# A change to a kernel

A Trainium2 kernel in raw Bass. Each change is traced through the code before it is run; then its result is given, and at the end why.

## The inputs

From the reference program:

~~~python
D_MODEL = 1024
BATCH = 1
SEQ = 512
DEPTH = 1
HEAD_DIM = 64
A_HEADS = 6
A_BRANCHES = ((128, 1), (512, 4), (2048, 16))
B_HEADS = 4
B_KEY_DIM = 32
B_VAL_DIM = 64
B_GATE_RANK = 16
B_GATE_TAU = 16.0
B_CHUNK = 16
C_HEADS = 6
C_BLOCK = 256
C_TOPK = 3
C_QCHUNK = 16
REL_BUCKETS = 32
REL_MAX_DIST = 2048
D_FF = 4 * D_MODEL
EPS = 1e-6
NEG_INF = -1e30
A_WIDTH = A_HEADS * HEAD_DIM
B_QK = B_HEADS * B_KEY_DIM
B_WIDTH = B_HEADS * B_VAL_DIM
C_WIDTH = C_HEADS * HEAD_DIM
MIX_WIDTH = A_WIDTH + B_WIDTH + C_WIDTH
IN_SIZES = (A_WIDTH, A_WIDTH, A_WIDTH, B_QK, B_QK, B_WIDTH, B_WIDTH, B_GATE_RANK, C_WIDTH, C_WIDTH, C_WIDTH)
IN_WIDTH = sum(IN_SIZES)
D_RNN = 1280
RNN_BLOCK = 64
N_RNN_BLOCKS = D_RNN // RNN_BLOCK
CONV_WIDTH = 4
LRU_C = 8.0
N_HEADS_MLA = 16
QK_NOPE = 64
QK_ROPE = 32
V_HEAD = 64
Q_LORA = 384
KV_LORA = 256
ROPE_THETA = 10000.0
Q_BLOCK = 128
D_FF_2 = 2816
FFN_CONV = 3
D_IN = D_RNN + Q_LORA + KV_LORA + QK_ROPE + 2 * D_MODEL
def setup_inputs(seed=0):
    out = dict(first_inputs(seed))
    for name, value in second_inputs(seed + 1).items():
        if name != "x":
            out[name + "_2"] = value
    return out
def setup_inputs(seed=0):
    import zlib
    import numpy as np
    out = dict(_drawn_inputs(seed))
    spreads = {}
    factors = {'norm1_w': 3.622,
     'gla_b_a': 4.137,
     'gla_norm_w': 8.0,
     'norm2_w': 3.366,
     'final_norm_w': 2.829,
     'b_ada_2': 3.409,
     'norm1_g_2': 8.0,
     'conv_b_2': 7.486,
     'b_gate_a_2': 64.0,
     'b_gate_x_2': 64.0,
     'q_norm_g_2': 8.0,
     'w_uq_2': 3.319,
     'kv_norm_g_2': 8.0,
     'norm2_g_2': 8.0,
     'ffn_conv_b_2': 33.593,
     'final_g_2': 7.708}
    for name, (base, spread) in spreads.items():
        noise = np.random.default_rng([zlib.crc32(name.encode()), seed]).standard_normal(out[name].shape)
        drawn = base * np.exp(spread * noise) if base else spread * noise
        out[name] = __import__('jax').numpy.asarray(drawn.astype(out[name].dtype))
    for name, factor in factors.items():
        out[name] = (out[name] * factor).astype(out[name].dtype)
    return out
~~~

## The kernel

This version passes the check below. Parts that the changes do not touch are left out, as marked.

~~~python
import math
from contextlib import ExitStack
import numpy as np
import concourse.bass as bass
from concourse import mybir
F32 = mybir.dt.float32
F32R = mybir.dt.float32r
I32 = mybir.dt.int32
ACT = mybir.ActivationFunctionType
ALU = mybir.AluOpType
AX_X = mybir.AxisListType.X
ds = bass.ds
P = 128
SEQ = 512
D_MODEL = 1024
KT = D_MODEL // P
TB = SEQ // P
# ... lines 18 to 20 left out
HEAD_DIM = 64
A_HEADS = C_HEADS = 6
A_BRANCHES = ((128, 1), (512, 4), (2048, 16))
B_HEADS, B_KEY, B_VAL, B_RANK, B_TAU = 4, 32, 64, 16, 16.0
REL_BUCKETS, REL_MAX_DIST = 32, 2048
A_W, C_W, B_QK, B_W = A_HEADS * HEAD_DIM, C_HEADS * HEAD_DIM, B_HEADS * B_KEY, B_HEADS * B_VAL
COL_AQ, COL_AK, COL_AV = 0, A_W, 2 * A_W
COL_B = 3 * A_W
COL_CQ = COL_B + 2 * B_QK + 2 * B_W + B_RANK
COL_CK, COL_CV = COL_CQ + C_W, COL_CQ + 2 * C_W
NB_B = 7
# ... lines 32 to 37 stand in the diff
CHUNK = 32
CHUNKS = SEQ // CHUNK
FF_GROUPS = 4 * D_MODEL // D_MODEL
ADA_COLS = 6 * D_MODEL // KT
X_PARTS = 4
ADA_DEEP = 4
ADA_LATE = 7
D_RNN, RNN_BLOCK, CONV_W, LRU_C = 1280, 64, 4, 8.0
RT = D_RNN // P
LOG_TERMS = tuple(range(17, 0, -2))
N_MLA, NOPE, ROPE, VH, Q_LORA, KV_LORA = 16, 64, 32, 64, 384, 256
QKD = NOPE + ROPE
# ... lines 50 to 54 left out
LAG = 4
# ... lines 56 to 66 left out
VEC = {}
# ... lines 68 to 70 left out
    VEC_ROWS.append((_at, sum(n for _, n in _g)))
    for _name, _n in _g:
        VEC[_name] = _at
        _at += _n
N_VEC = _at
C_IDENT, C_STRIP = 0, P
SUM_ROWS = P // GLA_GROUP
SUM_GROUPS = SUM_ROWS // B_HEADS
C_HEADSUM = C_STRIP + SEQ
# ... lines 80 to 82 left out
def shape_constants():
# ... lines 84 to 95 left out
    scale = math.sqrt(HEAD_DIM)
# ... lines 97 to 121 left out
class Steps:
    def __init__(self, eng, sem):
        self.eng, self.sem, self.before, self.k, self.at, self.inside = eng, sem, 0, 0, 0, False
# ... lines 125 to 127 left out
        self.k, self.at, self.per, self.inside = 0, per * i, per, True
    def leave(self, rounds):
        assert self.k == self.per, (self.k, self.per)
        self.before, self.k, self.at, self.inside = self.before + self.per * rounds, 0, 0, False
    def done(self, ins):
        self.k += 1
        ins.then_inc(self.sem, 1)
        self.eng.wait_ge(self.sem, self.at + (self.before + self.k))
# ... lines 136 to 140 left out
        self.n0, self.b0, self.nb, self.ks = Phase.slots, Phase.blocks, nb, ks
        Phase.slots += nb * len(ks)
        Phase.blocks += nb * counted
    def slot(self, n):
        return (self.n0 + n) % 2
    def bank(self, b):
        return (self.b0 + b) % 2
def hybrid_stack(nc, io, out):
    Phase.slots = Phase.blocks = 0
    ctx = ExitStack()
    with ctx:
        sems = {}
        def S(name):
            if name not in sems:
                sems[name] = ctx.enter_context(nc.semaphore(name))
            return sems[name]
# ... lines 157 to 165 left out
        xT = keep("xT", [P, KT, SEQ])
        actH_at = top[0]
        actH = keep("actH", [P, KT, SEQ], F32R)
        actL_at = top[0]
        actL = keep("actL", [P, KT, SEQ], F32R)
# ... lines 171 to 176 left out
        rtok = keep("rtok", [P, 6, TB])
        vec = keep("vec", [P, N_VEC])
# ... lines 179 to 183 left out
        rstd = keep("rstd", [P, SEQ])
        T_at = top[0]
        T = [keep(f"T{i}", [P, SEQ]) for i in range(6)]
        R = top[0]
        END = nc.sbuf_usable_end
        ident = const[:, C_IDENT:C_IDENT + P]
        strip = const[:, C_STRIP:C_STRIP + SEQ]
        def headsum(u):
            at = C_HEADSUM + SUM_ROWS - B_HEADS * (u + 1)
            return const[:, at:at + SUM_ROWS]
        epsc = const[:, C_EPS:C_EPS + 1]
        def region(specs, start=R):
            made, at = [], start
# ... lines 197 to 201 left out
        bT, qT, kT, Vt, oTok, oSq, Z, gqk, gpre, gQp, gKc, gkTok, gvTok, gskew, gband, gbandT = region([
# ... lines 203 to 225 left out
        xn, vrows, onehot, maskt, relb, tabs, wa2 = region([
# ... lines 227 to 252 left out
        ps = ctx.enter_context(nc.psum_tensor("ps", [P, 8, SEQ], F32))
# ... lines 254 to 257 left out
        gB = Phase(NB_B)
        gQK = Phase(4 * PAIRS // 2)
        gV = Phase(PAIRS)
# ... lines 261 to 282 left out
        s_mm = S("block_multiplied")
        s_ev = S("block_evacuated")
        def wcols(name, rows0, kts):
            return io[name][rows0:rows0 + kts * P, :].rearrange("(k p) c -> p k c", p=P)
# ... lines 287 to 289 left out
        for ph, dmas in ([(gB, 1), (gQK, 1), (gV, 1), (gOut, 3)] + [(g, 1) for pair in gFF for g in pair]
                         + [(gX, 1), (gGate, 1), (gLat, 1), (gRope, 3), (gPR, 1), (gVal, 1), (gHead, 9), (gPM, 1), (gOut2, 1),
                            (gUp, 1), (gDown, 1)]):
# ... lines 293 to 296 left out
        def landed(ph, j, i=0, per=2):
# ... lines 298 to 300 left out
        norms = [("n1", KT, 1, 1), ("n2", KT, 1, 2), ("n3", KT, 0, 2), ("n4", KT, 1, 2), ("nq", QT, 1, 0),
                 ("nkv", KVT, 1, 0), ("n5", KT, 1, 2), ("n6", KT, 0, 2)]
        def N(name, kind, v):
            if kind in ("mean", "power", "spread"):
                name = {"n3": "n4", "n4": "n3"}.get(name, name)
            apart = kind in ("squared", "added")
            if name == "n4" and apart:
                return S("n4_" + kind), v
# ... lines 309 to 315 stand in the diff
                          "added": (tiles - running) * (running > 0), "started": running == 2,
                          "summed": 1 if running else tiles, "done": tiles * (1 - split)}.get(kind, tiles * split)
        FF_SLOTS = 2 * KT
        block = ctx.enter_context(nc.Block())
        @block.sync
        def _(sp):
            def load(n, slot, pieces):
                if not isinstance(n, int) or n >= 2:
                    sp.wait_ge(s_lo, n - 1)
                for dst, src in pieces:
                    sp.dma_start(dst, src).then_inc(s_raw[slot], 16)
            def stream(ph, per, rounds, piece, first=0):
                def body(i):
                    for j in range(per):
                        slot = ph.slot(first + j)
                        load(per * i + (ph.n0 + first + j), slot, piece(i, j, slot))
                repeat(sp, rounds, body)
            def cols(view, kts, at):
# ... lines 334 to 346 stand in the diff
                if g == 0:
                    continue
                for name, n in names:
                    if name.startswith("ffn_conv_w"):
                        src = io["ffn_conv_w_2"][int(name[-1])]
                    elif name == "conv_w_2":
                        src = io[name].rearrange("k c -> (k c)")
                    else:
# ... lines 355 to 364 stand in the diff
            stream(gB, 1, 1, cols(w_in, KT, lambda i, j: COL_B + P * (NB_B - 1)), first=NB_B - 1)
            bases = (COL_AQ, COL_AK, COL_CQ, COL_CK)
            def qk_load(c, i, j):
                slot = gQK.slot(j)
                load(gQK.n0 + c, slot, [(Wraw[slot][:], w_in[:, :, ds(P * i + bases[j], P)])])
            def v_load(c, i, j):
                slot = gV.slot(j)
                load(gQK.n0 + c, slot, [(Wraw[slot][:], w_in[:, :, ds(P * i + (COL_AV, COL_CV)[j], P)])])
            for c in range(4 * PAIRS // 2):
                if c == 2:
                    sp.wait_ge(S("tab_stored"), 16)
# ... lines 376 to 378 left out
                if c == 11:
                    sp.wait_ge(*G("skewed", TB))
                    sp.dma_start(skew_dram, gskew[:].rearrange("p t h x -> p (t h x)")
                                 ).then_inc(S("gla_skew_stored"), 16)
                    sp.wait_ge(S("gla_skew_stored"), 16)
# ... lines 384 to 390 left out
            def strips(p):
                if p >= 2:
                    sp.wait_ge(S("a_logits"), 2 * TB * (p - 1))
# ... lines 394 to 396 left out
            for v in range(PAIRS):
                if v == 2:
                    sp.wait_ge(S("strips_stored"), 16)
# ... lines 400 to 416 left out
            sp.wait_ge(S("a_low"), PAIRS)
            def ff_group(o):
                for gi in range(2):
                    for half in range(2):
                        ph = gFF[gi][half]
                        def body(q, gi=gi, half=half, ph=ph):
                            for h in range(2):
# ... lines 424 to 431 left out
                                for j in range(2):
                                    e, c = 2 * h + j, 4 * KT * o + 4 * q + (2 * KT * gi + KT * half + 2 * h + j)
                                    if not isinstance(c, int) or c >= ADA_DEEP:
                                        sp.wait_ge(S("ada_used"), c - 2)
# ... lines 436 to 443 left out
            def rnn_gates(t, par):
                if not isinstance(t, int) or t >= 2:
                    sp.wait_ge(S("rnn_gated"), t - 1)
# ... lines 447 to 452 left out
            sp.wait_ge(S("bd_cleared"), 2)
            sp.dma_start(posr[:], io["positions_2"].to_broadcast([P, SEQ])).then_inc(S("reset_loaded"), 16)
# ... lines 455 to 468 left out
            sp.wait_ge(S("rnn_low"), RT)
            sp.dma_start(posb[:], io["positions_2"].to_broadcast([P, SEQ])).then_inc(S("pos_loaded"), 16)
# ... lines 471 to 485 left out
            for p in range(M_PAIRS):
                slot = gHead.slot(p)
                q_even, q_odd, keys = (Wraw[slot][:, a:b, :] for a, b in ((0, QT), (QT, 2 * QT), (2 * QT, KT)))
                at = 2 * QKD * p
# ... lines 490 to 511 left out
            for t in range(TB):
                sp.wait_ge(S(f"rows_scaled{t % 2}"), t // 2 + 1)
                sp.dma_start(y_rows[:, t, :], yrow[:, t, :]).then_inc(S("stored"), 16)
            sp.wait_ge(S("stored"), 16 * TB)
        @block.gpsimd
        def _(pool):
            def low(n, slot, kts=KT):
                pool.wait_ge(s_hi, n + 1)
                nc.gpsimd.tensor_tensor(WL[slot][:, 0:kts, :], Wraw[slot][:, 0:kts, :],
                                        WH[slot][:, 0:kts, :].bitcast(F32), ALU.subtract).then_inc(s_lo, 1)
            def lows(ph, per, rounds, first=0, extra=0):
                def body(i):
                    for j in range(per):
                        low((per + extra) * i + (ph.n0 + first + j), ph.slot(first + j), ph.ks[(first + j) % len(ph.ks)])
                repeat(pool, rounds, body)
            def power(name, at=0):
                pool.wait_ge(*N(name, "mean", 1))
                nc.gpsimd.tensor_tensor(rtok[:, at + 1, :], rtok[:, at, :], half[:], ALU.pow).then_inc(S("norm_power"), 1)
            nc.gpsimd.memset(half[:], -0.5).then_inc(S("half_set"), 1)
            nc.gpsimd.memset(ones[:], 1.0).then_inc(S("ones_set"), 1)
            nc.gpsimd.memset(gqk[:], 0.0).then_inc(S("gla_cleared"), 1)
            nc.gpsimd.memset(gpre[:], 0.0).then_inc(S("gla_cleared"), 1)
# ... lines 534 to 541 stand in the diff
            def a_normalize(p, i):
                n, off = (i + 1) * P, i * (i + 1) // 2 * P
                pool.wait_ge(S("a_recip"), TB * p + i + 1)
                nc.gpsimd.tensor_scalar(LP[:, p % 2, 0, off:off + n], LP[:, p % 2, 0, off:off + n],
                                        astat[:, 2, p % 2, i, 0:1], None, ALU.mult).then_inc(S("a_normed0"), 1)
            for v in range(PAIRS):
                low(gV.n0 + v, gV.slot(v))
# ... lines 549 to 607 left out
        def _(act):
            own = Steps(act, S("scalar_steps"))
            A = nc.scalar.activation
            def high(ph, j, n, loaded, kts=KT):
                act.wait_ge(*loaded)
                if not isinstance(n, int) or n >= 2:
                    act.wait_ge(s_mm, n - 1)
                slot = ph.slot(j)
                A(WH[slot][:, 0:kts, :], Wraw[slot][:, 0:kts, :], ACT.Copy).then_inc(s_hi, 1)
            def highs(ph, per, rounds, first=0):
                def body(i):
                    for j in range(per):
                        high(ph, first + j, per * i + (ph.n0 + first + j), landed(ph, first + j, i, per),
                             ph.ks[(first + j) % len(ph.ks)])
                repeat(act, rounds, body)
            def ff_high(ph, j, o, p, at=0):
                per = FF_SLOTS
                sem, v = landed(ph, j)
                high(ph, j, 2 * FF_SLOTS * o + 2 * p + (ph.n0 + j), (sem, 16 * per * o + 16 * p + v))
            def squares(name, tiles, src):
                for k in range(tiles):
                    if k >= 2:
                        act.wait_ge(*N(name, "summed", k - 1))
                    A(T[k % 2][:], src(k), ACT.Square).then_inc(S("norm_squared"), 1)
            def square(name, k, j, there, at=0, acc=5, weight=None):
                act.wait_ge(*there)
                if not isinstance(k, int) or k >= 3:
                    act.wait_ge(*N(name, "added", k - 2))
                A(T[acc if isinstance(k, int) and k == 0 else at + j][:], xT[:, ds(k, 1), :].rearrange("p a t -> p (a t)"),
                  ACT.Square, **({} if weight is None else {"scale": vec[:, ds(k + VEC[weight], 1)]})
                  ).then_inc(N(name, "squared", 0)[0], 1)
            def root(name, sums, dim, dst=None, bank=2):
                act.wait_ge(*N(name, "summed", sums))
                A((rstd if dst is None else dst)[:], ps[:, bank, :], ACT.Sqrt, bias=epsc, scale=1.0 / dim
                  ).then_inc(S("norm_root"), 1)
            def norm_highs(name, tiles, dsts, shift=None):
                for k in range(tiles):
# ... lines 645 to 662 stand in the diff
            own.done(A(nsp[:, 1, :], vec[:, VEC["lru_param_2"]:VEC["lru_param_2"] + RT], ACT.Abs))
            A(nsp[:, 1, :], nsp[:, 1, :], ACT.Exp, scale=-1.0).then_inc(S("lru_exp"), 1)
            highs(gB, 2, NB_B // 2 - 2, first=4)
            highs(gB, 1, 1, first=NB_B - 1)
            highs(gQK, 2, 1)
            act.wait_ge(s_ev, gB.b0 + NB_B)
# ... lines 669 to 673 left out
            A(gla_decay, T[0][:], ACT.Exp, scale=1.0 / B_TAU).then_inc(S("gla_alpha"), 1)
            act.wait_ge(S("gla_cleared"), 4)
            A(chunked(gpre[:, 0, :])[:, :, 1:], chunked(T[0][:])[:, :, 1:], ACT.Exp, scale=1.0 / B_TAU
              ).then_inc(S("gla_factors"), 1)
            A(chunked(gpre[:, 1, :])[:, :, 0:1], chunked(T[0][:])[:, :, 0:1], ACT.Exp, scale=1.0 / B_TAU
# ... lines 679 to 688 stand in the diff
                    A(gvTok[:, :, e * P:(e + 1) * P], ps[:, 5 + e, :].rearrange("p (t d) -> p t d", d=P), ACT.Copy
                      ).then_inc(S("gla_on_act"), 1)
            def gla_chunk_decay():
                act.wait_ge(*G("prefixed", 1))
                A(gG[:, :, 1:], chunked(gpre[:, 2, :])[:, 1:, CHUNK - 1].unsqueeze(1).to_broadcast([P, B_VAL, CHUNKS - 1]),
                  ACT.Copy).then_inc(S("gla_on_act"), 1)
            def gla_scores_out():
                act.wait_ge(S("gla_summed"), SUM_GROUPS)
                A(T[5][:], ps[:, 2, :], ACT.Copy).then_inc(S("gla_on_act"), 1)
            def gla_keys_out():
                act.wait_ge(*G("keys_turned", 1))
                A(gkTok[:].rearrange("p t d -> p (t d)"), ps[:, 5, :], ACT.Copy).then_inc(S("gla_on_act"), 1)
# ... lines 701 to 706 left out
            def gla_tokens_out():
                act.wait_ge(*G("read_out", 1))
                for h in range(B_HEADS):
                    A(oTok[:, :, h * B_VAL:(h + 1) * B_VAL],
                      ps[:, GLA_BANKS[h], 0:TB * B_VAL].rearrange("p (t v) -> p t v", v=B_VAL), ACT.Copy
                      ).then_inc(S("gla_on_act"), 1)
            for n in range(2 * PAIRS):
                if n + 2 < 2 * PAIRS:
# ... lines 715 to 721 stand in the diff
                    gla_chunk_decay()
                if n == 7:
                    gla_scores_out()
                if n == 8:
                    gla_keys_out()
                if n == 9:
                    gla_updates_out()
                if n == 11:
# ... lines 730 to 737 stand in the diff
                A(LP[:, p % 2, e, off:off + n], LP[:, p % 2, e, off:off + n], ACT.Exp,
                  bias=astat[:, 0, p % 2, i, e:e + 1], scale=-1.0, accum_out=astat[:, 1, p % 2, i, e:e + 1]
                  ).then_inc(S("a_exp"), 1)
            for v in range(PAIRS):
                if v + 2 < PAIRS:
                    high(gV, v + 2, gV.n0 + v + 2, landed(gV, v + 2))
                act.wait_ge(s_mm, gV.n0 + v + 1)
                if v >= 2:
                    act.wait_ge(S("v_turned"), v - 1)
                A(T[2 + v % 2][:], ps[:, gV.bank(v), :], ACT.Copy).then_inc(s_ev, 1)
                if v == 0:
                    act.wait_ge(S("gla_ms"), 1)
                    A(T[0][:, 0:16], T[0][:, 0:16], ACT.Sqrt, bias=epsc, scale=1.0 / B_VAL).then_inc(S("gla_root"), 1)
                if v:
                    values_turned(v - 1)
                if v == PAIRS - 1:
                    values_turned(v)
# ... lines 755 to 779 left out
            for e in range(2):
                act.wait_ge(S("gla_out"), e + 1)
                A(actH[:, 2 * A_W // P + e, :], bT[:, 4 + e, :], ACT.Copy).then_inc(S("gla_high"), 1)
# ... lines 783 to 796 left out
            def gained_high(k):
                act.wait_ge(*((S("out_read"), k + 1) if k < KT - 1 else (s_mm, gOut.n0 + KT)))
                act.wait_ge(s_ev, gOut.b0 + k + 1)
                A(actH[:, k, :], xT[:, k, :], ACT.Copy, scale=vec[:, VEC["norm2_w"] + k:VEC["norm2_w"] + k + 1]
                  ).then_inc(S("norm_high"), 1)
# ... lines 802 to 811 left out
            def hid_square(o, gi, p, j):
# ... lines 813 to 816 left out
                A(T[2 + j][:], T[j][:], ACT.Square).then_inc(S("hid_squared"), 1)
# ... lines 818 to 888 left out
            def gate_round(dst, t0, rnn=False, ahead=True):
# ... lines 890 to 893 left out
                def body(i):
# ... lines 895 to 909 left out
                    def between():
# ... lines 911 to 926 left out
            act.wait_ge(s_ev, gLat.b0 + QT)
# ... lines 928 to 932 left out
            act.wait_ge(s_ev, gLat.b0 + QT + KVT)
# ... lines 934 to 946 left out
            for b in range(0, 2 * TB, 2):
                act.wait_ge(S("m_valued"), b + 1)
                A(Vtok[b // 2][:, 0:SEQ], ps[:, b, :], ACT.Copy).then_inc(S("m_v_even"), 1)
            high(gHead, 1, gHead.n0 + 1, landed(gHead, 1))
            def keys_evac(p):
                for e in range(2):
                    q = slice(NOPE * e, NOPE * (e + 1))
                    act.wait_ge(S("m_k_made"), p + 1)
                    A(Kp[q, e, :], ps[q, 1, :], ACT.Copy).then_inc(S("m_k_ready"), 1)
# ... lines 956 to 984 left out
            def merged_high(p, j):
                act.wait_ge(S("merged"), 2 * p + (j + 1))
                A(actH[:, ds(2 * p + j, 1), :].rearrange("p a t -> p (a t)"), T[j][:], ACT.Copy).then_inc(S("merged_high"), 1)
            def pm_round(p):
                for j in range(2):
                    sem, v = landed(gPM, 2 + j)
                    high(gPM, j, 2 * p + (gPM.n0 + 2 + j), (sem, 16 * p + v))
# ... lines 992 to 1005 left out
            def up_high(t, j):
                act.wait_ge(S("up_product"), t + 1)
                A(UH[:, ds(t, 1), :].rearrange("p a t -> p (a t)"), act2[:, j, :], ACT.Copy).then_inc(S("up_high"), 1)
            def up_round(p):
                for j in range(2):
                    for h in range(2):
                        sem, v = landed(gUp, 2 * j + 2 + h)
                        high(gUp, h, 4 * p + (gUp.n0 + 2 * j + 2 + h), (sem, 32 * p + v))
# ... lines 1014 to 1042 left out
            for t in range(1, TB, 2):
                A(yrow[:, t, :], yrow[:, t, :], ACT.Copy, scale=rtok[:, 1, t:t + 1]).then_inc(S("rows_scaled1"), 1)
        @block.vector
        def _(dve):
            own = Steps(dve, S("vector_steps"))
# ... lines 1048 to 1059 stand in the diff
                    return
                dve.wait_ge(*N(name, "squared", k + 1))
                if not isinstance(k, int) or k >= 2:
                    dve.wait_ge(*N(name, "added", k - 1))
                V.tensor_tensor(T[acc][:], T[acc][:], T[at + j][:], ALU.add).then_inc(N(name, "added", 0)[0], 1)
            def adds(ph, name, gate=None, per=1):
                def body(i):
                    for j in range(2):
                        dve.wait_ge(s_mm, 2 * per * i + (ph.n0 + per * (j + 1)))
                        x = xT[:, ds(2 * i + j, 1), :].rearrange("p a t -> p (a t)")
                        if gate is None:
                            V.tensor_tensor(x, ps[:, ph.bank(j), :], x, ALU.add).then_inc(s_ev, 1)
                        else:
                            V.scalar_tensor_tensor(x, ps[:, ph.bank(j), :], mod[:, ds(2 * i + (gate + j), 1)], x,
                                                   ALU.mult, ALU.add).then_inc(s_ev, 1)
                        add_square(name, 2 * i + j, j)
# ... lines 1076 to 1083 stand in the diff
                dve.wait_ge(*N(name, "started", 1))
                own.done(V.tensor_scalar(rtok[:, 4, :], ps[:, first, 0:TB], 1.0 / D_MODEL, EPS, ALU.mult, ALU.add))
                dve.wait_ge(*N(name, "summed", 1))
                V.scalar_tensor_tensor(rtok[:, 0, :], ps[:, last, 0:TB], 1.0 / D_MODEL, rtok[:, 4, :], ALU.mult, ALU.add
                                       ).then_inc(S("norm_mean"), 1)
            def norm_scaled(name, k, src, gain, by):
                V.scalar_tensor_tensor(T[2 + k % 4][:], src(k), gain(k), by, ALU.mult, ALU.mult
                                       ).then_inc(S("norm_scaled"), 1)
            def norm_split(name, tiles, src, gain, dstL, dstH, shift=None, bank=2):
                for k in range(tiles):
                    if k >= 2:
                        low(name, k - 2, dstL, dstH, shift)
                    if k >= 4:
                        dve.wait_ge(*N(name, "low", k - 3))
# ... lines 1098 to 1100 left out
            def norm_plain(src, gain, dst, by):
                for k in range(KT):
                    V.scalar_tensor_tensor(dst(k), src(k), gain(k), by, ALU.mult, ALU.mult).then_inc(S("norm_done"), 1)
            def norm_parts(name, *args, **kw):
                dve.wait_ge(*N(name, "spread", 1))
                norm_split(name, *args, **kw)
            def low(name, k, dstL, dstH, shift):
                dve.wait_ge(*N(name, "high", k + 1))
                t = T[2 + k % 4][:]
                if shift is None:
                    V.tensor_tensor(dstL(k), t, dstH(k).bitcast(F32), ALU.subtract).then_inc(S("norm_low"), 1)
# ... lines 1112 to 1131 stand in the diff
            dve.wait_ge(S("tabs_made"), 1)
            dve.wait_ge(S("tables_loaded"), 64)
            for h in range(2):
                q = slice(h * TAB // 2, (h + 1) * TAB // 2)
# ... lines 1136 to 1145 left out
                own.done(V.tensor_tensor(sp0, sp0, sp2, ALU.mult))
                own.done(V.tensor_scalar(sp0, sp0, 1.0 / term, None, ALU.add))
            own.done(V.scalar_tensor_tensor(sp1, sp1, 2.0, sp0, ALU.mult, ALU.mult))
            own.done(V.tensor_scalar(sp0, vec[:, VEC["lru_param_2"]:VEC["lru_param_2"] + RT], -1.0, 0.0,
# ... lines 1150 to 1161 stand in the diff
            dve.wait_ge(S("gla_factors"), 2)
            own.done(V.tensor_tensor_scan(gpre[:, 2, :], gpre[:, 0, :], gpre[:, 1, :], 0.0, ALU.mult, ALU.add))
            V.tensor_tensor(gQp[:], gpre[:, 2, :], gla_query, ALU.mult).then_inc(S("gla_on_dve"), 1)
            def carried_keys(d):
                return chunked(gE[d % 3][:] if d else bT[:, 1, :])
# ... lines 1167 to 1174 left out
            def gla_weigh(d):
                if d:
                    dve.wait_ge(S("gla_carried"), d)
                if d >= 2 * GLA_GROUP:
                    dve.wait_ge(S("gla_summed"), d // GLA_GROUP - 1)
                V.tensor_tensor(chunked(gqk[:, d % (2 * GLA_GROUP), :])[:, :, d:], carried_keys(d)[:, :, d:],
# ... lines 1181 to 1196 stand in the diff
                part = lambda t: t[:, b * B_VAL // 2:(b + 1) * B_VAL // 2, :].rearrange("p v c -> p (v c)")
                V.tensor_tensor_scan(part(gS), part(gG), part(gU), 0.0, ALU.mult, ALU.add).then_inc(S("gla_on_dve"), 1)
# ... lines 1199 to 1204 stand in the diff
                            ).then_inc(S("gla_ms"), 1)
            dve.wait_ge(S("gla_root"), 1)
            own.done(V.reciprocal(T[0][:, 0:TB * B_HEADS], T[0][:, 0:TB * B_HEADS]))
# ... lines 1208 to 1221 left out
            def pair_low(pre, p, dstL, dstH):
                dve.wait_ge(S(pre + "_high"), p + 1)
                q = lambda t: t[:, ds(p, 1), :].rearrange("p a t -> p (a t)")
                V.tensor_tensor(q(dstL), ps[:, 7, :], q(dstH).bitcast(F32), ALU.subtract).then_inc(S(pre + "_low"), 1)
# ... lines 1226 to 1275 left out
            def gained_low(k):
                dve.wait_ge(*N("n2", "high", k + 1))
                V.scalar_tensor_tensor(actL[:, k, :], xT[:, k, :], vcol("norm2_w", k), actH[:, k, :].bitcast(F32),
                                       ALU.mult, ALU.subtract).then_inc(S("norm_low"), 1)
            peeled(dve, KT // 2 - 1, adds(gOut, "n2"))
            for k in range(KT - 2, KT):
# ... lines 1282 to 1284 left out
                dve.wait_ge(s_mm, gOut.n0 + k + 1)
                V.tensor_tensor(xT[:, k, :], ps[:, gOut.bank(k), :], xT[:, k, :], ALU.add).then_inc(s_ev, 1)
                if k == KT - 2:
                    dve.wait_ge(*N("n2", "squared", k + 1))
                    dve.wait_ge(*N("n2", "added", k - 1))
# ... lines 1290 to 1293 left out
            dve.wait_ge(*N("n2", "spread", 1))
# ... lines 1295 to 1309 left out
            def ff_group(o):
                for gi in range(2):
                    one, two = gFF[gi]
                    def first(p, h, one=one, gi=gi):
                        for j in range(2):
                            f = 2 * KT * o + 2 * p + (KT * gi + j)
                            dve.wait_ge(s_mm, 2 * FF_SLOTS * o + 2 * p + (one.n0 + j + 1))
# ... lines 1317 to 1320 left out
                        for j in range(2):
# ... lines 1322 to 1324 left out
                            V.tensor_tensor(u(UL), T[2 + j][:], u(UH).bitcast(F32), ALU.subtract).then_inc(S("hid_low"), 1)
# ... lines 1326 to 1380 left out
            def conv(t, j):
# ... lines 1382 to 1386 left out
                for k in range(1, CONV_W):
                    ins = V.scalar_tensor_tensor(y(k), ps[:, gX.bank(j), 0:SEQ - k], w(CONV_W - 1 - k), y(k),
# ... lines 1389 to 1559 left out
            def up_pair(t, j):
# ... lines 1561 to 1567 left out
                V.tensor_tensor(u(UL), act2[:, j, :], u(UH).bitcast(F32), ALU.subtract).then_inc(S("up_low"), 1)
# ... lines 1569 to 1574 left out
            def down_round(i):
                for j in range(2):
                    k = 2 * i + j
                    dve.wait_ge(s_mm, 2 * len(DOWN_KS) * i + (gDown.n0 + len(DOWN_KS) * (j + 1)))
                    x = xT[:, ds(k, 1), :].rearrange("p a t -> p (a t)")
                    V.scalar_tensor_tensor(x, ps[:, gDown.bank(j), :], mod[:, ds(2 * i + (5 * KT + j), 1)], x,
                                           ALU.mult, ALU.add).then_inc(s_ev, 1)
                    dve.wait_ge(s_ev, 2 * i + (gDown.b0 + j + 1))
# ... lines 1583 to 1596 left out
        def _(pe):
# ... lines 1598 to 1602 left out
            def block_product(ph, n, j, q, actin, k0, ready, evac, after=None, read=None):
# ... lines 1604 to 1609 left out
                for k in range(kts):
# ... lines 1611 to 1614 left out
                    if k == kts - 1:
                        mm.then_inc(s_mm, 1)
# ... lines 1617 to 1632 left out
            x_in = lambda part, k: (actH, actL)[part][:, k, :]
            def mean_square(name, tiles, bank=2):
                for k in range(tiles):
                    pe.wait_ge(*N(name, "squared", k + 1))
# ... lines 1637 to 1642 left out
            def sum_first(name, acc=5, bank=2):
                pe.wait_ge(*N(name, "added", KT - 2))
                norm_columns(acc, bank).then_inc(S("norm_started"), 1)
            def sum_last(name, last=1, bank=5):
                pe.wait_ge(*N(name, "squared", KT))
                norm_columns(last, bank).then_inc(S("norm_summed"), 1)
            def spread(name, ready, bank=2, at=1):
# ... lines 1650 to 1654 left out
            def keep_clock(n, bank=7):
                for _ in range(n):
                    MM(ps[:, bank, 0:P], ident, ones[:], start=True, stop=True)
# ... lines 1658 to 1664 left out
            def pair_product(ph, n, actin, ready, evac, order=range(KT), lag=KT, between=None):
                for step in range(KT + lag):
                    if between is not None:
                        between(step)
                    for j, at in ((0, step), (1, step - lag)):
                        if not 0 <= at < KT:
                            continue
                        if at == 0:
                            pe.wait_ge(s_lo, n + j + 1)
                            for sem, v in evac(j):
                                pe.wait_ge(sem, v)
                        k = order[at]
                        if j == 0:
                            pe.wait_ge(*ready(k))
                        mm = three(ps[:, ph.bank(j), :], WH[ph.slot(j)][:, k, :], WL[ph.slot(j)][:, k, :], actin(0, k),
                                   actin(1, k), at == 0, at == KT - 1)
                        if at == KT - 1:
                            mm.then_inc(s_mm, 1)
            pe.wait_ge(S("ones_set"), 1)
# ... lines 1684 to 1712 stand in the diff
            mm.then_inc(S("tabs_made"), 1)
            products(gB, 2, NB_B // 2 - 1, x_in, first=2)
            products(gB, 1, 1, x_in, first=NB_B - 1)
            def gla_turn_values():
                for e in range(2):
                    for t in range(TB):
                        mm = nc.tensor.transpose(ps[:, 5 + e, t * P:(t + 1) * P], bT[:, 2 + e, t * P:(t + 1) * P], ident)
# ... lines 1720 to 1782 left out
            def gla_between(n):
                def after(k):
                    if n == 0 and k == 1:
                        pe.wait_ge(s_ev, gB.b0 + NB_B)
                        MM(ps[:, 2, :], wa2[:], bT[0:B_RANK, NB_B - 1, :], start=True, stop=True).then_inc(S("gla_z"), 1)
# ... lines 1788 to 1808 left out
            def turn_values(v):
                pe.wait_ge(s_ev, gV.b0 + v + 1)
                if v >= 2:
                    pe.wait_ge(S("values_turned"), v - 1)
# ... lines 1813 to 1821 left out
            def a_turn(p, i):
                off = i * (i + 1) // 2 * P
                if p == 0 and i == 0:
                    pe.wait_ge(S("values_turned"), PAIRS)
# ... lines 1826 to 1869 left out
            n2 = lambda k: N("n2", "low", k + 1)
# ... lines 1871 to 1882 left out
            def ff_group(o):
                for gi in range(2):
# ... lines 1885 to 1892 left out
                    pair_product(one, n + one.n0, x_in, n2, lambda j: [(S("x_added"), blocks - 1 + j) if blocks
                                                                       else (s_ev, gOut.b0 + KT - 1 + j)],
                                 between=None if blocks else n2_factors)
# ... lines 1896 to 1990 left out
            def m_scores(p, i):
                n = (i + 1) * P
                for e in range(2):
                    at = 2 * TB * p + 2 * i + e
# ... lines 1995 to 2008 left out
            def m_weigh(p):
# ... lines 2010 to 2013 left out
                for k in range(TB):
                    for e in range(2):
                        at = VH * (2 * p + e)
# ... lines 2017 to 2058 left out
            pair_product(gUp, gUp.n0, x_in, lambda k: N("n5", "low", k + 1), lambda j: [(s_ev, gOut2.b0 + KT - 1 + j)],
                         lag=LAG)
# ... lines 2061 to 2088 left out
def kernel(**inputs):
# ... lines 2090 to 2092 left out
    arrays, io = {}, {}
# ... lines 2094 to 2097 left out
        io[name] = ap if name in WITHOUT_LAYERS or name.startswith("const") else ap[0]
# ... lines 2099 to 2106 left out
~~~

## The check

Each version is built for the chip and then run in the instruction-level simulator with its race detector on. The run must end, and the outputs must be finite and agree with the reference within bounds. A version can fail by a data race, a semaphore race, a deadlock, NaN or inf, wrong values, a read of memory that it has not written, or a refusal by the build. The simulator fills memory that was never written with NaN and refuses most reads of bytes that still belong to an earlier tile. The race detector takes semaphore waits and drains, with what follows from them, as order. Queue order serves between TensorE's matmuls and transposes, except in the row-tile case below; on another engine it does not order a compute instruction's write after an earlier compute instruction's read, whatever the distance. It also counts as data races, when nothing orders them, two engines on one PSUM bank and 32-partition quadrant, reads included; two matmuls from different row tiles of one tiling mode into one bank and quadrant; and two Pool instructions in which different Q7 cores both read or both write the same 16 partitions, the cores being counted from each operand's start partition. A wait on an engine's compute instruction covers its earlier compute instructions. Most reads of SBUF or PSUM bytes last written under another tensor's name are refused, padding included.

## Change 1, to the kernel above

~~~diff
--- before.py
+++ after.py
@@ -32,6 +32,7 @@
 PAIRS = (A_HEADS + C_HEADS) // 2
 TAB = SEQ + P
 GLA_GROUP = 4
+QK_AT = (4, 9, 14, 21, 27)
 EARLY = 2
 EARLY_SCORED = {2: (2, 5), 3: (1, 4, 7), 4: (2, 5), 5: (0,)}
 EARLY_EXPS = {2: (0, 1), 3: (2, 3), 4: (4, 5, 6, 7)}
@@ -309,7 +310,7 @@
             for other, tiles, split, running in norms:
                 if other == name:
                     return S("norm_" + kind), v
-                if other == "n1" and kind in ("squared", "added", "started", "summed") or other == "n2" and kind == "scaled":
+                if other == "n1" and kind in ("squared", "added", "started", "summed") or other in ("n1", "n2") and kind == "scaled":
                     continue
                 if other != "n4" or not apart:
                     v += {"root": running == 0, "mean": running > 0, "power": running > 0, "spread": running > 0, "squared": tiles,
@@ -334,13 +335,16 @@
                 return lambda i, j, slot: [(Wraw[slot][:, 0:kts, :], view[:, :, ds(at(i, j), P)])]
             sp.dma_start(ident, io["const_tile"][:, C_IDENT:C_IDENT + P]).then_inc(S("ident_loaded"), 16)
             x_rows = io["x"][0].rearrange("(t p) d -> p t d", p=P)
+            sp.dma_start(vrows[0:KT, 0, :], io["norm1_w"].rearrange("(r c) -> r c", c=P)).then_inc(S("gain_loaded"), 16)
+            w_in = wcols("w_in", 0, KT)
+            b_cols = cols(w_in, KT, lambda i, j: COL_B + P * j)
+            def b_load(j):
+                load(gB.n0 + j, gB.slot(j), b_cols(0, j, gB.slot(j)))
             for h in range(X_PARTS):
                 q = slice(h * D_MODEL // X_PARTS, (h + 1) * D_MODEL // X_PARTS)
                 sp.dma_start(xn[:, :, q], x_rows[:, :, q]).then_inc(S(f"x_loaded{h}"), 16)
-            sp.dma_start(vrows[0:KT, 0, :], io["norm1_w"].rearrange("(r c) -> r c", c=P)).then_inc(S("gain_loaded"), 16)
-            w_in = wcols("w_in", 0, KT)
-            b_cols = cols(w_in, KT, lambda i, j: 2 * P * i + (COL_B + P * j))
-            stream(gB, 2, 1, b_cols)
+                if h < 2:
+                    b_load(h)
             sp.dma_start(const[:, P:N_CONST], io["const_tile"][:, P:N_CONST]).then_inc(S("const_loaded"), 16)
             for g, names in enumerate(VEC_GROUPS):
                 r = 0
@@ -355,10 +359,11 @@
                         src = io[name]
                     sp.dma_start(vrows[r:r + n, g, :], src.rearrange("(r c) -> r c", c=P)).then_inc(S("vec_loaded"), 16)
                     r += n
+            b_load(2)
             for dst, src in ((onehot, io["const_onehot"]), (maskt, io["const_mask"]), (relb, io["rel_bias"]),
                              (wa2, io["gla_w_a2"])):
                 sp.dma_start(dst[:], src).then_inc(S("tables_loaded"), 16)
-            stream(gB, 2, 1, cols(w_in, KT, lambda i, j: COL_B + 2 * P + P * j), first=2)
+            b_load(3)
             stream(gB, 2, NB_B // 2 - 2, cols(w_in, KT, lambda i, j: 2 * P * i + (COL_B + 4 * P + P * j)), first=4)
             sp.wait_ge(S("tabs_ready"), 2)
             sp.dma_start(tab_dram, tabs[:]).then_inc(S("tab_stored"), 16)
@@ -534,8 +539,8 @@
             nc.gpsimd.memset(gG[:], 0.0).then_inc(S("gla_cleared"), 1)
             nc.gpsimd.memset(gskew[:], 0.0).then_inc(S("gla_cleared"), 1)
             pool.wait_ge(S("half_set"), 1)
+            lows(gB, 2, 1)
             power("n1")
-            lows(gB, 2, 1)
             lows(gB, 2, NB_B // 2 - 1, first=2)
             lows(gB, 1, 1, first=NB_B - 1)
             lows(gQK, 2, 2 * PAIRS // 2)
@@ -645,18 +650,36 @@
                     act.wait_ge(*N(name, "scaled", k + 1))
                     A(dsts(k), T[2 + k % 4][:], ACT.Copy if shift is None else ACT.Identity,
                       **({} if shift is None else {"bias": shift(k)})).then_inc(S("norm_high"), 1)
-            for h in range(2):
-                for part in range(h * X_PARTS // 2, (h + 1) * X_PARTS // 2):
-                    act.wait_ge(S(f"x_loaded{part}"), 16)
+            def x_high(k):
+                act.wait_ge(S("x_transposed"), k + 1)
+                A(actH[:, k, :], ps[:, 4 + k % 4, :], ACT.Copy, scale=vec[:, VEC["norm1_w"] + k:VEC["norm1_w"] + k + 1]
+                  ).then_inc(S("norm_high"), 1)
+            def x_squares(n0, at, a, b):
                 for t in range(TB):
-                    n = TB * h + t
-                    if n >= 6:
-                        act.wait_ge(S("x_squared"), n - 5)
-                    A(T[n % 6][:], xn[:, t, h * SEQ:(h + 1) * SEQ], ACT.Square, accum_out=rtok[:, 2 + h, t:t + 1]
+                    if n0 + t >= 6:
+                        act.wait_ge(S("x_squared"), n0 + t - 5)
+                    A(T[(n0 + t) % 6][:, 0:b - a], xn[:, t, a:b], ACT.Square, accum_out=rtok[:, at, t:t + 1]
                       ).then_inc(S("x_squared"), 1)
-            highs(gB, 2, 1)
+            part = D_MODEL // X_PARTS
+            act.wait_ge(S("vecs_turned"), 1)
+            x_high(0)
+            x_high(1)
+            highs(gB, 1, 1)
+            x_high(2)
+            x_high(3)
+            act.wait_ge(S("x_loaded0"), 16)
+            act.wait_ge(S("x_loaded1"), 16)
+            x_squares(0, 2, 0, 2 * part)
+            highs(gB, 1, 1, first=1)
+            x_high(4)
+            x_high(5)
+            act.wait_ge(S("x_loaded2"), 16)
+            x_squares(TB, 3, 2 * part, 3 * part)
+            x_high(6)
+            x_high(7)
+            act.wait_ge(S("x_loaded3"), 16)
+            x_squares(2 * TB, 5, 3 * part, D_MODEL)
             act.wait_ge(S("const_loaded"), 16)
-            norm_highs("n1", KT, lambda k: actH[:, k, :])
             highs(gB, 2, 1, first=2)
             act.wait_ge(S("vecs_turned"), len(VEC_GROUPS))
             A(cact[:], vec[:, VEC["c_2"]:VEC["c_2"] + KT], ACT.Silu).then_inc(S("c_ready"), 1)
@@ -679,10 +702,6 @@
               ).then_inc(S("gla_factors"), 1)
             A(bT[:, 4:6, :], bT[:, 4:6, :], ACT.Silu).then_inc(S("gla_silu"), 1)
             act.wait_ge(S("tab_stored"), 16)
-            def qk_evac(i, j):
-                act.wait_ge(s_mm, 4 * i + (gQK.n0 + j + 1))
-                A((qT, kT)[j % 2][:, ds(i + (PAIRS // 2) * (j // 2), 1), :].rearrange("p a t -> p (a t)"),
-                  ps[:, gQK.bank(j), :], ACT.Copy).then_inc(s_ev, 1)
             def gla_values_out():
                 for e in range(2):
                     act.wait_ge(*G("values_turned", e + 1))
@@ -715,7 +734,6 @@
                     high(gQK, 2 + n % 4, gQK.n0 + n + 2, landed(gQK, 2 + n % 4, n // 4, 4))
                 else:
                     high(gV, n + 2 - 2 * PAIRS, gV.n0 + n + 2 - 2 * PAIRS, landed(gV, n + 2 - 2 * PAIRS))
-                qk_evac(n // 4, n % 4)
                 if n == 0:
                     gla_values_out()
                 if n == 1:
@@ -730,8 +748,10 @@
                     gla_tokens_out()
             def values_turned(v):
                 act.wait_ge(S("v_turned"), v + 1)
-                A(Vt[:, v // 2 + PAIRS // 2 * (v % 2), :, :].rearrange("p t d -> p (t d)"), ps[:, 5 + v % 2, :], ACT.Copy
-                  ).then_inc(S("values_turned"), 1)
+                for t in range(TB):
+                    ins = A(Vt[:, v // 2 + PAIRS // 2 * (v % 2), t, :], ps[:, 5 + v % 2, t * P:(t + 1) * P], ACT.Copy,
+                            scale=rtok[:, 1, t:t + 1])
+                ins.then_inc(S("values_turned"), 1)
             def a_exp(p, i, e):
                 n, off = (i + 1) * P, i * (i + 1) // 2 * P
                 act.wait_ge(S("a_logits"), 2 * TB * p + 2 * i + e + 1)
@@ -1048,12 +1068,15 @@
             V = nc.vector
             def vcol(name, k=0):
                 return vec[:, VEC[name] + k:VEC[name] + k + 1]
-            def copies(ph, per, rounds, dst, first=0, after=0):
+            def copies(ph, per, rounds, dst, first=0, by=None):
                 def body(i):
                     for j in range(per):
                         n = per * i + (ph.n0 + first + j)
                         dve.wait_ge(s_mm, n + 1)
-                        V.tensor_copy(dst(i, j), ps[:, ph.bank(first + j), :]).then_inc(s_ev, 1)
+                        if by is None:
+                            V.tensor_copy(dst(i, j), ps[:, ph.bank(first + j), :]).then_inc(s_ev, 1)
+                        else:
+                            V.tensor_tensor(dst(i, j), ps[:, ph.bank(first + j), :], by, ALU.mult).then_inc(s_ev, 1)
                 repeat(dve, rounds, body)
             def add_square(name, k, j, at=0, acc=5):
                 if isinstance(k, int) and k in (0, KT - 1):
@@ -1076,8 +1099,9 @@
                 return body
             def mean(name, first=2, last=5):
                 if name == "n1":
-                    dve.wait_ge(S("x_squared"), 2 * TB)
+                    dve.wait_ge(S("x_squared"), 3 * TB)
                     own.done(V.tensor_tensor(rtok[:, 4, :], rtok[:, 2, :], rtok[:, 3, :], ALU.add))
+                    own.done(V.tensor_tensor(rtok[:, 4, :], rtok[:, 4, :], rtok[:, 5, :], ALU.add))
                     V.tensor_scalar(rtok[:, 0, :], rtok[:, 4, :], 1.0 / D_MODEL, EPS, ALU.mult, ALU.add
                                     ).then_inc(S("norm_mean"), 1)
                     return
@@ -1112,20 +1136,22 @@
                 else:
                     V.scalar_tensor_tensor(dstL(k), t, shift(k), dstH(k).bitcast(F32), ALU.add, ALU.subtract
                                            ).then_inc(S("norm_low"), 1)
-            for k in range(KT):
-                dve.wait_ge(S("x_transposed"), k + 1)
-                V.tensor_copy(xT[:, k, :], ps[:, 4 + k % 4, :]).then_inc(S("x_turned"), 1)
             def vectors(g, bank):
                 at, n = VEC_ROWS[g]
                 dve.wait_ge(S("vec_transposed"), g + 1)
                 V.tensor_copy(vec[:, at:at + n], ps[:, bank, 0:n]).then_inc(S("vecs_turned"), 1)
             vectors(0, 3)
+            dve.wait_ge(S("vecs_turned"), 1)
+            for k in range(KT):
+                dve.wait_ge(S("x_transposed"), k + 1)
+                V.tensor_copy(xT[:, k, :], ps[:, 4 + k % 4, :]).then_inc(S("x_turned"), 1)
+                dve.wait_ge(*N("n1", "high", k + 1))
+                V.scalar_tensor_tensor(actL[:, k, :], ps[:, 4 + k % 4, :], vcol("norm1_w", k), actH[:, k, :].bitcast(F32),
+                                       ALU.mult, ALU.subtract).then_inc(S("norm_low"), 1)
             mean("n1")
-            dve.wait_ge(S("x_turned"), KT)
-            dve.wait_ge(S("vecs_turned"), 1)
-            norm_parts("n1", KT, lambda k: xT[:, k, :], lambda k: vcol("norm1_w", k), lambda k: actL[:, k, :],
-                       lambda k: actH[:, k, :])
-            copies(gB, 2, 1, lambda i, j: bT[:, j, :])
+            dve.wait_ge(*N("n1", "spread", 1))
+            own.done(V.tensor_copy(rstd[:], ps[:, 2, :]))
+            copies(gB, 2, 1, lambda i, j: bT[:, j, :], by=rstd[:])
             for g in range(1, len(VEC_GROUPS)):
                 vectors(g, 2 + g)
             dve.wait_ge(S("vecs_turned"), len(VEC_GROUPS))
@@ -1150,12 +1176,17 @@
                                      ALU.mult, ALU.max))
             own.done(V.tensor_tensor(sp0, sp0, sp1, ALU.add))
             own.done(V.tensor_scalar(sp0, sp0, -LRU_C, None, ALU.mult))
-            copies(gB, 2, NB_B // 2 - 1, lambda i, j: bT[:, ds(2 * i + (2 + j), 1), :].rearrange("p a t -> p (a t)"), first=2)
-            copies(gB, 1, 1, lambda i, j: bT[:, NB_B - 1, :], first=NB_B - 1)
+            copies(gB, 2, NB_B // 2 - 1, lambda i, j: bT[:, ds(2 * i + (2 + j), 1), :].rearrange("p a t -> p (a t)"), first=2,
+                   by=rstd[:])
+            copies(gB, 1, 1, lambda i, j: bT[:, NB_B - 1, :], first=NB_B - 1, by=rstd[:])
+            def qk_evac(n):
+                i, j = divmod(n, 4)
+                copies(gQK, 1, 1, lambda _, __: (qT, kT)[j % 2][:, i + PAIRS // 2 * (j // 2), :], first=n, by=rstd[:])
             dve.wait_ge(s_ev, gB.b0 + NB_B)
             own.done(V.tensor_scalar(gla_query, bT[:, 0, :], float(B_KEY ** -0.5), None, ALU.mult))
             dve.wait_ge(S("gla_z"), 1)
             V.tensor_scalar(T[0][:], ps[:, 2, :], vcol("gla_b_a"), 0.0, ALU.add, ALU.min).then_inc(S("gla_zmin"), 1)
+            qk_evac(0)
             dve.wait_ge(S("gla_log"), 1)
             V.tensor_tensor(T[0][:], T[0][:], T[1][:], ALU.subtract).then_inc(S("gla_logsig"), 1)
             dve.wait_ge(S("gla_alpha"), 1)
@@ -1181,16 +1212,22 @@
                                 chunked(gla_query)[:, :, d:], ALU.mult).then_inc(S("gla_weighted"), 1)
                 V.tensor_copy(chunked(gKc[:])[:, :, CHUNK - 1 - d:CHUNK - d], carried_keys(d)[:, :, CHUNK - 1:]
                               ).then_inc(S("gla_kept"), 1)
+            qk_evac(1)
             gla_carry(1)
             for d in range(CHUNK):
                 gla_weigh(d)
                 if d + 2 < CHUNK:
                     gla_carry(d + 2)
+                if d in QK_AT:
+                    qk_evac(2 + QK_AT.index(d))
+            qk_evac(7)
             dve.wait_ge(*G("scores_turned", 1))
             for t in range(TB):
                 V.tensor_copy(gskew[:, t, :, 0:CHUNK].rearrange("p h (s g) -> p h s g", g=GLA_GROUP),
                               ps[:, 3, t * P:(t + 1) * P].rearrange("p (g s h) -> p h s g", g=GLA_GROUP, s=SUM_GROUPS)
                               ).then_inc(S("gla_on_dve"), 1)
+            qk_evac(8)
+            qk_evac(9)
             dve.wait_ge(*G("updates_out", 4))
             dve.wait_ge(*G("chunk_decay", 1))
             for b in range(2):
@@ -1199,6 +1236,8 @@
             dve.wait_ge(S("gla_band_loaded"), 16 * P // CHUNK)
             V.transpose(gbandT[:].rearrange("p g j -> p (g j)"), gband[:].rearrange("p g j -> p (g j)")
                         ).then_inc(S("gla_on_dve"), 1)
+            qk_evac(10)
+            qk_evac(11)
             dve.wait_ge(*G("tokens_out", 4))
             own.done(V.tensor_tensor(oSq[:], oTok[:], oTok[:], ALU.mult))
             V.tensor_reduce(T[0][:, 0:TB * B_HEADS], oSq[:].rearrange("p t (h v) -> p (t h) v", v=B_VAL), AX_X, ALU.add
@@ -1684,29 +1723,36 @@
             for _ in range(8):
                 MM(ps[:, 3, 0:P], ones[:], ones[:], start=True, stop=True)
             pe.wait_ge(S("ident_loaded"), 16)
-            for k in range(KT):
-                pe.wait_ge(S(f"x_loaded{k * X_PARTS // KT}"), 16)
-                if k >= 4:
-                    pe.wait_ge(S("x_turned"), k - 3)
-                for t in range(TB):
-                    mm = nc.tensor.transpose(ps[:, 4 + k % 4, t * P:(t + 1) * P], xn[:, t, k * P:(k + 1) * P], ident)
-                mm.then_inc(S("x_transposed"), 1)
             def turn_vectors(g, bank):
                 n = VEC_ROWS[g][1]
                 nc.tensor.transpose(ps[:, bank, 0:n], vrows[0:n, g, :], ident[0:n, 0:n]).then_inc(S("vec_transposed"), 1)
             pe.wait_ge(S("gain_loaded"), 16)
             turn_vectors(0, 3)
-            keep_clock(8, 0)
+            def turn_x(k):
+                pe.wait_ge(S(f"x_loaded{k * X_PARTS // KT}"), 16)
+                if k >= 4:
+                    pe.wait_ge(S("x_turned"), k - 3)
+                    pe.wait_ge(*N("n1", "low", k - 3))
+                for t in range(TB):
+                    mm = nc.tensor.transpose(ps[:, 4 + k % 4, t * P:(t + 1) * P], xn[:, t, k * P:(k + 1) * P], ident)
+                mm.then_inc(S("x_transposed"), 1)
+            for k in range(KT // 2):
+                turn_x(k)
+            def x_between(step):
+                if step in (2, 4):
+                    turn_x(step + 2)
+                    turn_x(step + 3)
+            n1 = lambda k: N("n1", "low", k + 1)
+            pair_product(gB, gB.n0, x_in, n1, lambda j: [], lag=LAG, between=x_between)
             spread("n1", N("n1", "power", 1))
             pe.wait_ge(S("const_loaded"), 16)
-            n1 = lambda k: N("n1", "low", k + 1)
-            pair_product(gB, gB.n0, x_in, n1, lambda j: [], lag=LAG)
             pe.wait_ge(S("vec_loaded"), 16 * sum(len(g) for g in VEC_GROUPS[1:]))
             pe.wait_ge(S("x_turned"), KT)
             pe.wait_ge(S("vecs_turned"), 1)
             for g in range(1, len(VEC_GROUPS)):
                 turn_vectors(g, 2 + g)
             pe.wait_ge(S("tables_loaded"), 64)
+            pe.wait_ge(s_ev, gB.b0 + 1)
             for h in range(2):
                 mm = MM(ps[0:2 * PAIRS, (7, 2)[h], 0:TAB // 2], relb[:], onehot[:, h * TAB // 2:(h + 1) * TAB // 2],
                         start=True, stop=True)
~~~

### Trace

1. Hunks in order.
- `QK_AT` constant added, five entries.
- `N`: n1 no longer counts for `norm_scaled`.
- Sync: the gain load moves ahead of x; the gB loads become `b_load(0..3)`, spread among the x parts, vec rows and tables.
- Pool: `lows(gB, 2, 1)` moves before `power("n1")`.
- Scalar: new `x_high` (PSUM banks 4–7 to actH, `norm_high`), new `x_squares` (T, rtok columns 2, 3, 5), interleaved with the two gB highs; `norm_highs("n1")` is gone.
- Scalar: `qk_evac` removed, and `values_turned` now scales by `rtok[:, 1, t]`.
- Vector: `copies` gains `by`; `mean` adds a third sum; x copy and actL are made from banks 4–7; rstd is copied from bank 2; gB is evacuated with `rstd`.
- Vector: `qk_evac(0..11)` is placed through the GLA code.
- TensorE: vectors are turned first; x turns 4–7 run inside gB's pair product; spread comes after it; a new `s_ev` wait precedes the tabs products.

2. Sync loads. `load` waits on `s_lo` only for n >= 2. `b_load(0)` and `b_load(1)` need nothing. `b_load(2)` waits `s_lo` >= 1 and `b_load(3)` waits >= 2. Could they block something the first two lows need? The four x parts, the gain row, the const tile and the vec rows are all issued before `b_load(2)`, so the lows depend on nothing behind it. The tables sit after `b_load(2)`, and TensorE asks for them only after the pair product. Closed.

3. Pool. `low(0)` needs `s_hi` 1 and `low(1)` needs `s_hi` 2. The scalar engine's second high comes after x_high(0..3) and the first squares, none of which wait on Pool. `power` now follows, and TensorE asks for it only in `spread`, after the pair product. No cycle.

4. `x_squares`. The calls use n0 = 0, 4, 8, so n runs 0..11. From n = 6 there is a wait on `x_squared` >= n-5: n = 6 waits 1, so the write of T[0] by n = 0 is finished; n = 11 waits 6, so T[5] is free. Widths are 512, 256, 256. rtok has 6 columns of TB, so column 5 exists. `mean` waits 3*TB = 12, and its two adds are each closed by `own.done`. The sums cover 0..1023. Fine.

5. x path on TensorE. Steps 0 and 1 of the pair product need `s_lo` 1 and `norm_low` 1, 2. At step 2, turn_x(4) waits `x_turned` 1 and low 1, and turn_x(5) waits 2 and 2. At step 4, turn_x(6) and turn_x(7) wait 3 and 4. The vector engine gives these from k = 0..3, needing x_high(0..3), which wait only on `vecs_turned` and `x_transposed` 1..4 plus the first gB high. `vecs_turned` comes from Vector's `vectors(0, 3)`, now ahead of its x loop, which waits for TensorE's `turn_vectors(0, 3)`, now issued before the turns. No deadlock. Before turn_x(4) overwrites bank 4, low(0) has finished, and low(0) waited for high(0), so both readers are gone.

6. The readers of banks 4–7 against each other. Scalar:
`act.wait_ge(S("x_transposed"), k + 1)` then `A(actH[:, k, :], ps[:, 4 + k % 4, :], ACT.Copy, scale=...)`.
Vector:
`dve.wait_ge(S("x_transposed"), k + 1)` then `V.tensor_copy(xT[:, k, :], ps[:, 4 + k % 4, :])`, and only after it `dve.wait_ge(*N("n1", "high", k + 1))`.
Is anything ordering the copy against x_high of the same k?
- k = 0: both engines have `vecs_turned` >= 1 and `x_transposed` >= 1. Both then read bank 4, all four quadrants. The scalar engine waits on no `x_turned`; the vector engine's wait on `norm_high` 1 stands after its copy. Nothing orders the pair.
- k = 3: bank 7, the same conditions at 4. The vector engine has passed high 3 and then copies, while the scalar engine runs x_high(3) straight after x_high(2).
- k = 7: bank 7 again, same pattern.

The second vector read, the `scalar_tensor_tensor` to actL, is ordered behind `norm_high` k + 1. The first is not. The Trainium skill's PSUM page says that a ScalarE read and a VectorE read of one bank and quadrant at once collide even though neither writes, and that guarding must go by bank and quadrant. The check counts reads as well. This is followed to a failure: an unordered bank conflict on all eight tiles.

7. Other bank uses. Is bank 2 free when the tabs product writes it? The vector engine copies rstd from bank 2 under `own.done`, then evacuates gB 0, incrementing `s_ev`; TensorE waits `s_ev` >= gB.b0 + 1. Bank 7's h = 0 write is covered by low 8, which every `ready(k)` of the pair product has passed.

8. Arithmetic. gB products hold W applied to x*gain; multiplying by the spread rstd along tokens restores the norm. q and k take the same factor. Values are scaled per token after the turn, where partitions are tokens of block t, matching `rtok[:, 1, t]`. `values_turned` increments on its last of four copies, and a wait on it covers the earlier ones. rtok column 1 is ordered by Pool → spread → TensorE → `v_turned`.

9. `s_ev` has a second place. Vector does qk_evac(0), (1), five in QK_AT as 2..6, then 7, 8, 9, 10, 11: twelve in all, matching 2 * PAIRS. The scalar engine adds gV's increments. May gV 0's increment come before qk_evac(11)'s? The scalar engine waits `s_mm` gV.n0 + 1, and the bank of gV 0 is that of block 10, not 11. Whether TensorE's wait for gV asks more stands in left-out lines, so a semaphore race here is only possible. Most of the waits inside `gla_between` are also unseen, so a cycle there cannot be ruled in.

10. Weighing. The conflict of step 6 occurs at the start of the run, on printed lines, for every k, with both engines released by the same increment. It is met before the possible `s_ev` confusion of step 9. Every other access traced is closed. The forecast is a data race: a PSUM bank conflict between the scalar engine's `x_high` and the vector engine's `tensor_copy` on banks 4–7.

Verdict before the run: it fails with a data race (chance of passing: 5 in 100).

### Result

The version failed with a data race.

~~~text
PsumBankConflict: PSUM bank conflict (core 0): Activation READ(ps) and the earlier DVE READ(ps) both use PSUM bank 4, partitions 0-31, and nothing orders them: the earlier instruction is DVE instruction #2 and engine Activation is only synchronized with DVE instructions through #1.
Prior Instruction I-3982 : DVE TensorCopy wait:S[x_transposed]>=1 out=[dt.float32@xT_49_set:[[4096, 128], [1, 512]]] in=[dt.float32@ps_set+2048:[[4096, 128], [1, 512]]]  update:S[x_turned]++1
Current Instruction I-1966 : ACT Activation wait:S[x_transposed]>=1 out=[dt.float32r@actH_50_set:[[4096, 128], [1, 512]]] in=[dt.float32@ps_set+2048:[[4096, 128], [1, 512]], 0, dt.float32@vec_62_set:[[368, 128], [1, 1]], 0] func=ActivationFunctionType.Copy  update:S[norm_high]++1
~~~

## Trying a fix

Step 6 found this: the message's bank 4 pair, Activation `x_high(0)` and DVE `tensor_copy`, both waiting on `x_transposed` 1. The copy must follow `norm_high`. Moving `qk_evac` to Vector likely also lost `tab_stored` before its writes, and step 9's order before the first `gV` increment.

~~~diff
--- before.py
+++ after.py
@@ -765,4 +765,6 @@
                 if v >= 2:
                     act.wait_ge(S("v_turned"), v - 1)
+                if v == 0:
+                    act.wait_ge(s_ev, gV.b0)
                 A(T[2 + v % 2][:], ps[:, gV.bank(v), :], ACT.Copy).then_inc(s_ev, 1)
                 if v == 0:
@@ -1145,6 +1147,6 @@
             for k in range(KT):
                 dve.wait_ge(S("x_transposed"), k + 1)
+                dve.wait_ge(*N("n1", "high", k + 1))
                 V.tensor_copy(xT[:, k, :], ps[:, 4 + k % 4, :]).then_inc(S("x_turned"), 1)
-                dve.wait_ge(*N("n1", "high", k + 1))
                 V.scalar_tensor_tensor(actL[:, k, :], ps[:, 4 + k % 4, :], vcol("norm1_w", k), actH[:, k, :].bitcast(F32),
                                        ALU.mult, ALU.subtract).then_inc(S("norm_low"), 1)
@@ -1187,4 +1189,5 @@
             dve.wait_ge(S("gla_z"), 1)
             V.tensor_scalar(T[0][:], ps[:, 2, :], vcol("gla_b_a"), 0.0, ALU.add, ALU.min).then_inc(S("gla_zmin"), 1)
+            dve.wait_ge(S("tab_stored"), 16)
             qk_evac(0)
             dve.wait_ge(S("gla_log"), 1)
~~~

Both Vector reads of each x bank now follow `x_high`, which waits only on `vecs_turned` and `x_transposed`, so no cycle arises. The wait for `gV.b0` counts all twelve `qk_evac` increments, and none of them needs Scalar work from the value loop. `tab_stored` follows Vector's earlier table work. The remaining risk is a cycle or an unordered access between the `qk_evac` calls and the left-out `gla_between` lines. A pass is more likely than not. Chance of passing: 69 in 100.

The patched version passed the check.

The run confirms that the conflict is gone and that the patched version ends; it was not run on a chip. Moving the copy behind `norm_high` cures the fault and gives up the overlap of the xT copy with `x_high` of the same k. The copy did not have to be the later read: a Scalar wait for `x_turned` k + 1 before `x_high(k)` would order the pair as well. The try also names too few waits for `x_high`: the later calls stand in Scalar's queue behind the first two weight highs, the squares and their loads. None of these waits for a Vector copy of the same k, so its conclusion that no cycle arises holds. The wait on `tab_stored` guessed at left-out layout and adds more order than the message asked for.

## Why change 1 failed

The deciding rule stands in the check and in the Trainium skill's PSUM page: two engines on one PSUM bank and quadrant must be ordered, reads included. In the kernel before the change only Vector read banks 4 to 7 here; the scalar engine took its operand from `T`, behind `norm_scaled`.

A chip would likely be harmed. The PSUM page measured the collision error on every execute when overlapping ScalarE and VectorE reads shared a bank and quadrant, with mostly wrong data. That this pair overlaps in time is likely, since one increment frees both; not run.

The trace in hindsight. Step 6 decided it, and the message confirms k = 0. Its claim for the other seven tiles follows from the same lines, but no run shows it. Step 7 is loose where it says that every `ready(k)` has passed low 8: `ready(k)` waits for low k + 1, so only the last one waits for low 8, and the pair product has passed it by then.

Step 9 rested on left-out lines and left the `s_ev` order between `qk_evac(11)` and the first gV evacuation open. The failing run does not settle it. In the patched version `act.wait_ge(s_ev, gV.b0)` at v = 0 puts all earlier evacuations before that increment; whether the wait was needed is not run. The possible cycle through `gla_between` does not occur in the patched version, which ended.

To carry over. When a change brings a second engine, reading or writing, to a PSUM bank and quadrant, check that semaphore waits, direct or through other engines, order the two accesses; one producer's increment that releases both engines does not order them.
